# A change to a kernel

A Trainium2 kernel in Tile. Each change is traced through the code before it is run; then its result is given, and at the end why.

## The reference

~~~python
import jax, jax.numpy as jnp
from jax import lax
import numpy as np
D_MODEL = 1024
BATCH = 1
SEQ = 1024
DEPTH = 1
CONV_CH = D_MODEL
CONV_WIDTH = 31
N_HEADS = 16
HEAD_DIM = 64
ATTN_DIM = N_HEADS * HEAD_DIM
DILATION_GROUPS = ((128, 1), (512, 4), (2048, 16))
ATTN_BLOCK = 128
D_FF = 2816
FFN_CONV_WIDTH = 3
EPS = 1e-6
SPLITS = (2 * CONV_CH, 2 * CONV_CH + ATTN_DIM, 2 * CONV_CH + 2 * ATTN_DIM, 2 * CONV_CH + 3 * ATTN_DIM)
IN_COLS = 2 * CONV_CH + 3 * ATTN_DIM + 2 * D_MODEL
kernel_name = "hybrid_conformer_conv_dilated_attn_block"
def rms_norm(x, g):
    xf = x.astype(jnp.float32)
    xf = xf * lax.rsqrt(jnp.mean(xf * xf, axis=-1, keepdims=True) + EPS)
    return (xf * g.astype(jnp.float32)).astype(x.dtype)
def causal_depthwise_conv(u, w, b):
    width, ch = w.shape
    out = lax.conv_general_dilated(
        u, w[:, None, :].astype(u.dtype), window_strides=(1,), padding=[(width - 1, 0)],
        dimension_numbers=('NWC', 'WIO', 'NWC'), feature_group_count=ch)
    return out + b.astype(u.dtype)
def alibi_slopes(n_heads):
    return 2.0 ** (-8.0 * jnp.arange(1, n_heads + 1, dtype=jnp.float32) / n_heads)
def dilated_window_attention(q, k, v, slopes, window, dilation):
    B, S, H, Dh = q.shape
    n_back = window // dilation
    L = S // dilation
    nb = -(-L // ATTN_BLOCK)
    Lp = nb * ATTN_BLOCK
    def to_sub(t):
        t = t.reshape(B, L, dilation, H, Dh).transpose(0, 2, 1, 3, 4).reshape(B * dilation, L, H, Dh)
        t = jnp.pad(t, ((0, 0), (0, Lp - L), (0, 0), (0, 0)))
        return t.reshape(B * dilation, nb, ATTN_BLOCK, H, Dh)
    def with_prev(t):
        prev = jnp.pad(t, ((0, 0), (1, 0), (0, 0), (0, 0), (0, 0)))[:, :-1]
        return jnp.concatenate([prev, t], axis=2)
    qb = to_sub(q)
    kc = with_prev(to_sub(k))
    vc = with_prev(to_sub(v))
    scores = jnp.einsum('nbqhd,nbkhd->nbhqk', qb, kc)
    steps = (jnp.arange(ATTN_BLOCK)[:, None] + ATTN_BLOCK) - jnp.arange(2 * ATTN_BLOCK)[None, :]
    valid = (steps >= 0) & (steps <= n_back)
    first_block = (jnp.arange(nb) == 0)[:, None, None]
    prev_cols = (jnp.arange(2 * ATTN_BLOCK) < ATTN_BLOCK)[None, None, :]
    valid = valid[None] & ~(first_block & prev_cols)
    dist = (steps * dilation).astype(jnp.float32)
    scores = scores - slopes[:, None, None] * dist
    scores = jnp.where(valid[None, :, None], scores, -jnp.inf)
    m = jnp.max(scores, axis=-1, keepdims=True)
    p = jnp.exp(scores - m)
    den = jnp.sum(p, axis=-1)
    o = jnp.einsum('nbhqk,nbkhd->nbqhd', p, vc) / jnp.swapaxes(den, 2, 3)[..., None]
    lse = jnp.swapaxes(m[..., 0] + jnp.log(den), 2, 3)
    def from_sub(t):
        rest = t.shape[3:]
        t = t.reshape(B, dilation, Lp, *rest)[:, :, :L]
        return jnp.swapaxes(t, 1, 2).reshape(B, S, *rest)
    return from_sub(o), from_sub(lse)
def setup_inputs(seed: int = 0) -> dict:
    key = jax.random.key(seed)
    ks = jax.random.split(key, 18)
    f32 = jnp.float32
    def nrm(k, shape, scale):
        return jax.random.normal(k, shape, f32) * scale
    return {
        'x': nrm(ks[0], (BATCH, SEQ, D_MODEL), 1.0),
        'norm1_g': 1.0 + nrm(ks[1], (DEPTH, D_MODEL), 0.1),
        'w_in': nrm(ks[2], (DEPTH, D_MODEL, IN_COLS), D_MODEL ** -0.5),
        'gate_b': nrm(ks[3], (DEPTH, 2 * D_MODEL), 0.02),
        'conv_w': nrm(ks[4], (DEPTH, CONV_WIDTH, CONV_CH), CONV_WIDTH ** -0.5),
        'conv_b': nrm(ks[5], (DEPTH, CONV_CH), 0.02),
        'conv_norm_g': 1.0 + nrm(ks[6], (DEPTH, CONV_CH), 0.1),
        'w_conv_out': nrm(ks[7], (DEPTH, CONV_CH, D_MODEL), CONV_CH ** -0.5),
        'q_norm_g': 1.0 + nrm(ks[8], (DEPTH, HEAD_DIM), 0.1),
        'k_norm_g': 1.0 + nrm(ks[9], (DEPTH, HEAD_DIM), 0.1),
        'w_attn_out': nrm(ks[10], (DEPTH, ATTN_DIM, D_MODEL), ATTN_DIM ** -0.5),
        'w_out': nrm(ks[11], (DEPTH, D_MODEL, D_MODEL), D_MODEL ** -0.5),
        'norm2_g': 1.0 + nrm(ks[12], (DEPTH, D_MODEL), 0.1),
        'w_up': nrm(ks[13], (DEPTH, D_MODEL, 2 * D_FF), D_MODEL ** -0.5),
        'ffn_conv_w': nrm(ks[14], (DEPTH, FFN_CONV_WIDTH, 2 * D_FF), FFN_CONV_WIDTH ** -0.5),
        'ffn_conv_b': nrm(ks[15], (DEPTH, 2 * D_FF), 0.02),
        'w_down': nrm(ks[16], (DEPTH, D_FF, D_MODEL), D_FF ** -0.5),
    }
def reference(x, norm1_g, w_in, gate_b, conv_w, conv_b, conv_norm_g, w_conv_out,
              q_norm_g, k_norm_g, w_attn_out, w_out, norm2_g, w_up, ffn_conv_w,
              ffn_conv_b, w_down):
    B, S, _ = x.shape
    slopes = alibi_slopes(N_HEADS)
    for l in range(DEPTH):
        h = rms_norm(x, norm1_g[l])
        z = h @ w_in[l].astype(h.dtype)
        glu_in, q, k, v, gate_logits = jnp.split(z, SPLITS, axis=-1)
        a_val, a_gate = jnp.split(glu_in, 2, axis=-1)
        a = a_val * jax.nn.sigmoid(a_gate)
        a = causal_depthwise_conv(a, conv_w[l], conv_b[l])
        a = jax.nn.silu(rms_norm(a, conv_norm_g[l]))
        y_a = a @ w_conv_out[l].astype(a.dtype)
        q = rms_norm(q.reshape(B, S, N_HEADS, HEAD_DIM), q_norm_g[l]).astype(jnp.float32) * HEAD_DIM ** -0.5
        k = rms_norm(k.reshape(B, S, N_HEADS, HEAD_DIM), k_norm_g[l]).astype(jnp.float32)
        v = v.reshape(B, S, N_HEADS, HEAD_DIM).astype(jnp.float32)
        outs, lses = [], []
        for window, dilation in DILATION_GROUPS:
            o_g, lse_g = dilated_window_attention(q, k, v, slopes, window, dilation)
            outs.append(o_g)
            lses.append(lse_g)
        mix = jax.nn.softmax(jnp.stack(lses), axis=0)
        o = jnp.einsum('gbsh,gbshd->bshd', mix, jnp.stack(outs))
        o = o.astype(x.dtype).reshape(B, S, ATTN_DIM)
        y_b = o @ w_attn_out[l].astype(o.dtype)
        g = jax.nn.sigmoid(gate_logits + gate_b[l].astype(gate_logits.dtype))
        g_a, g_b = jnp.split(g, 2, axis=-1)
        x = x + (g_a * y_a + g_b * y_b) @ w_out[l].astype(x.dtype)
        h = rms_norm(x, norm2_g[l])
        u = causal_depthwise_conv(h @ w_up[l].astype(h.dtype), ffn_conv_w[l], ffn_conv_b[l])
        u_val, u_gate = jnp.split(u, 2, axis=-1)
        x = x + (jax.nn.silu(u_gate) * u_val) @ w_down[l].astype(x.dtype)
    return x
_drawn_inputs = setup_inputs
def setup_inputs(seed=0):
    import zlib
    import numpy as np
    out = dict(_drawn_inputs(seed))
    spreads = {}
    factors = {'gate_b': 8.0, 'conv_b': 4.126, 'q_norm_g': 4.121, 'k_norm_g': 3.58, 'ffn_conv_b': 4.043}
    for name, (base, spread) in spreads.items():
        noise = np.random.default_rng([zlib.crc32(name.encode()), seed]).standard_normal(out[name].shape)
        drawn = base * np.exp(spread * noise) if base else spread * noise
        out[name] = __import__('jax').numpy.asarray(drawn.astype(out[name].dtype))
    for name, factor in factors.items():
        out[name] = (out[name] * factor).astype(out[name].dtype)
    return out
~~~

## The kernel

This version passes the check below. Parts that the changes do not touch are left out, as marked.

~~~python
import itertools
from collections import deque
from contextlib import ExitStack
import numpy as np
import concourse.bass as bass
import concourse.bacc as bacc
import concourse.tile as tile
from concourse import mybir
from concourse.bass_utils import run_bass_kernel_spmd
from concourse.masks import make_identity
from concourse._compat import with_exitstack
F32 = mybir.dt.float32
F32R = mybir.dt.float32r
AF = mybir.ActivationFunctionType
ALU = mybir.AluOpType
AX = mybir.AxisListType
PSUM = bass.MemoryType.PSUM
DRAM = bass.MemoryType.DRAM
P = 128
D = 1024
T = 1024
KT = D // P
H = 16
DH = 64
DFF = 2816
FT = DFF // P
CW = 31
FW = 3
EPS = 1e-6
LAG = 2
WARM = 7
FRONT = (0, 1, 0, 0, 0, 0, 1, 1)
BEHIND = (0, 1, 0, 2, 2, 0, 1, 1)
BACK = 12
READ = 5
DEEP = 2
NEAR_END = 4
VALUES = 6
COPIES = (-1, 0, 1)
APART = (2, 3, 4, 5, 6)
# ... lines 41 to 47 stand in the diff
C_CB = C_CW + KT * CW
C_CG = C_CB + KT
C_GB = C_CG + KT
C_FW = C_GB + 2 * KT
C_FB = C_FW + 2 * FT * FW
C_QG = C_FB + 2 * FT
C_KG = C_QG + 1
C_N = C_KG + 1
@with_exitstack
def block_kernel(ctx: ExitStack, tc: tile.TileContext, x, xT, x0, g2, pack, mask,
                 w_first, w_ch, w_qkv, w_co, w_ao, w_o, w_up, w_down, out):
    nc = tc.nc
    act, dve, pool, pe, sp = nc.scalar, nc.vector, nc.gpsimd, nc.tensor, nc.sync
    cst = ctx.enter_context(tc.tile_pool(name="cst", bufs=1))
    wp = ctx.enter_context(tc.tile_pool(name="wp", bufs=1))
    psB = ctx.enter_context(tc.tile_pool(name="psB", bufs=4, space=PSUM))
    pairs_cm = tc.tile_pool(name="psA", bufs=2, space=PSUM)
    psA = [pairs_cm.__enter__()]
    dr = ctx.enter_context(tc.tile_pool(name="dr", bufs=1, space=DRAM))
    def big_ps(name):
        return psA[0].tile([P, T], F32, tag="A", name=name)
    def bank_ps(name):
        return psB.tile([P, 512], F32, tag="B", name=name)
    pk = cst.tile([P, C_N], F32, name="pk")
    ident = cst.tile([P, P], F32, name="ident")
    ones = cst.tile([P, P], F32, name="ones")
    mhalf = cst.tile([P, 8], F32, name="mhalf")
    few = cst.tile([P, 8], F32, name="few")
    qkg, warm = few[:, 0:1], few[:, 1:8]
    def split(hi, lo, src):
        act.activation(hi, src, AF.Copy)
        dve.tensor_tensor(out=lo, in0=src, in1=hi.bitcast(F32), op=ALU.subtract)
    def stage(src, name):
        raw = wp.tile([P, 1024], F32, tag="raw", bufs=4, name=f"raw_{name}")
        sp.dma_start(raw.rearrange("p (a b) -> p a b", a=src.shape[1]) if len(src.shape) == 3 else raw, src)
        return raw
# ... lines 84 to 88 left out
    def wpiece(src, name, raw=None):
        raw = stage(src, name) if raw is None else raw
# ... lines 91 to 107 left out
        for half in range(2):
# ... lines 109 to 111 left out
        half, c0 = tt // 4, (tt % 4) * P
# ... lines 113 to 131 left out
    dq, dk = ([dr.tile([P, 2, 4, T], F32R, name=f"{n}{i}") for i in range(2)] for n in ("dq", "dk"))
    dv = [dr.tile([T, 8, P], F32R, name=f"dv{i}") for i in range(2)]
    db12 = [dr.tile([P, 4, 512], F32R, name=f"db12_{i}") for i in range(2)]
    dgate = [dr.tile([P, T], F32, name=f"dgate{i}") for i in range(16)]
    da = dr.tile([P, KT, T], F32, name="da")
    dya = [dr.tile([P, T], F32, name=f"dya{i}") for i in range(8)]
    do_ = dr.tile([KT, 2, P, T], F32, name="do")
    dff = [dr.tile([P, T], F32, name=f"dff{i}") for i in range(FT)]
# ... lines 140 to 144 left out
    count = [0, 0, 0]
    marks = [0, 0]
    def ask_piece(hi, lo, src):
        pieces.append((hi, lo, src, count[2]))
        count[0] += 1
    half_done, highs = [], []
    def piece_low():
        while half_done:
            hi, lo, src = half_done.pop(0)
            dve.tensor_tensor(out=lo, in0=src, in1=hi.bitcast(F32), op=ALU.subtract)
            count[1] += 1
    def piece_high(age=0):
        if pieces and count[2] - pieces[0][3] >= age:
            hi, lo, src, _ = pieces.popleft()
            highs.append(act.activation(hi, src, AF.Copy))
            half_done.append((hi, lo, src))
# ... lines 161 to 164 left out
    def side_steps(hT, da, firsts, seconds):
# ... lines 166 to 174 left out
        def ask_conv(half, k):
# ... lines 176 to 178 left out
            marks[half] = count[0]
        def gate(c, half):
            def go(w):
# ... lines 182 to 189 left out
                for _ in range(KT - 1):
                    yield next(steps)
                next(steps)
# ... lines 193 to 196 left out
            uses.append((w_ch[16 + c], f"gt{c}", go))
        def conv_out(c, half):
            def go(w):
# ... lines 200 to 203 left out
                for _ in range(KT - 1):
                    yield next(steps)
                next(steps)
# ... lines 207 to 210 left out
            uses.append((w_co[c], f"co{c}", go))
        for half in (1, 0):
            for c in firsts:
                gate(c, half)
        for half in range(2):
# ... lines 216 to 226 left out
        for i, (_, n, go) in enumerate(uses):
            while len(got) < min(len(keys), keys.index(n) + 3):
# ... lines 229 to 232 left out
                got[keys[k]] = w, count[0]
# ... lines 234 to 236 left out
            while count[1] < need:
                one_piece()
            yield from go(w)
    def load_split(dst, src, half, name, ks=range(0, KT, 2)):
# ... lines 241 to 254 left out
    p1_cm = tc.tile_pool(name="ph1", bufs=1)
    p1 = p1_cm.__enter__()
    if True:
        def room(n, a):
            t = pT.tile([P, 2048], F32, tag=f"{n}{a}", name=f"room_{n}{a}")
            return [t[:, 0:1024], t[:, 1024:2048]]
        rooms = [t for n, a in (("t1", 0), ("t1", 1), ("t2", 0), ("t2", 1)) for t in room(n, a)]
        rooms4 = room("t4", 1)
        g1c = p1.tile([P, KT], F32, name="g1c")
        bias2 = p1.tile([P, KT], F32, name="bias2")
        xt_ = [[rooms4[i - 2] if i > 1 and not half else
                p1.tile([P, CW - 1 + T], F32, tag="apad", bufs=9, name=f"xT{half}_{i}") for i in range(4)]
               for half in range(2)]
        xts = [[t[:, 0 if i or half else KT :][:, 0:T].rearrange("p (a b) -> p a b", a=2) for i, t in enumerate(ts)]
# ... lines 269 to 275 left out
                sp.dma_start(of_piece(raw0, k)[:, c],
                             w_first[k].rearrange("p c -> (p c)").rearrange("(i p c) -> i p c", i=len(sides(k)), p=P)[i])
        for k in range(KT):
            if k:
                sp.dma_start(xk(0, k), xT[0, k])
            else:
                sp.dma_start(xt_[0][0][:, 0 : KT + 512], x0)
            first_weights(k)
        xn = [None] * 8
        def natural(tt):
            xn[tt] = rooms[tt - 2] if tt > 1 else p1.tile([P, CW - 1 + T], F32, tag="apad", bufs=9, name=f"xn_{tt}")[:, 0:T]
            return sp.dma_start(xn[tt], x[tt * P : (tt + 1) * P, :])
        for tt in range(4, 8):
            natural(tt)
        for i in range(4):
            sp.dma_start(xts[1][i], xT[1, 2 * i : 2 * i + 2].rearrange("k p t -> p k t"))
        for tt in range(2):
            natural(tt)
        pool.memset(ones, 1.0)
        make_identity(nc, ident)
        pool.memset(mhalf, -0.5)
        pool.tensor_copy(g1c, xt_[0][0][:, 0:KT])
        hT = hb_tiles(hb1, "hT")
        st1 = p1.tile([P, 2, 8], F32, name="st1")
        fr = p1.tile([P, 8], F32R, name="fr")
        ones_r = p1.tile([P, P], F32R, name="ones_r")
        def squares(tt):
            act.activation(xn[tt], xn[tt], AF.Square, accum_out=st1[:, 0, tt : tt + 1])
        def factors(half):
            c = slice(half * 4, half * 4 + 4)
            rstd_of(st1[:, 1, c], st1[:, 0, c], D, st1[:, 0, c])
        def spread(half):
            ps = bank_ps(f"psr_{half}")
            for i, dg in enumerate(dgs[half]):
                pe.matmul(ps, ones_r, dg, start=(i == 0), stop=(i == 1))
            return ps
# ... lines 312 to 318 stand in the diff
                                  in1=f.unsqueeze(2).to_broadcast([P, 4, P]), op=ALU.mult)
            dve.tensor_scalar(fr[:, c], st1[:, 1, c], 1.0, None, op0=ALU.mult)
            diagonal(dgs[half][0], fr[:, c].bitcast(F32))
            dve.tensor_tensor(out=st1[:, 1, c], in0=st1[:, 1, c], in1=fr[:, c].bitcast(F32), op=ALU.subtract)
            diagonal(dgs[half][1], st1[:, 1, c])
        rows = [None, None]
        def high(half, k, scale=None):
            kw = {} if scale is None else {"scale": scale}
            act.activation(hT[0][half][:, k, :], xk(half, k), AF.Copy, **kw)
        def raw_high(k):
            if k:
                high(0, k, g1c[:, k : k + 1])
            else:
                dve.tensor_scalar(hT[0][0][:, 0, :], xk(0, 0), xt_[0][0][:, 0:1], 1.0, op0=ALU.mult, op1=ALU.mult)
        def raw_low(k):
            dve.scalar_tensor_tensor(out=hT[1][0][:, k, :], in0=xk(0, k), scalar=g1c[:, k : k + 1],
                                     in1=hT[0][0][:, k, :].bitcast(F32), op0=ALU.mult, op1=ALU.subtract)
        def normed(half, k):
            dve.scalar_tensor_tensor(out=xk(half, k), in0=xk(half, k), scalar=g1c[:, k : k + 1],
                                     in1=rows[half], op0=ALU.mult, op1=ALU.mult)
        def low(half, k):
            return dve.tensor_tensor(out=hT[1][half][:, k, :], in0=xk(half, k), in1=hT[0][half][:, k, :].bitcast(F32),
                              op=ALU.subtract)
        wfirst = [[wp.tile([P, 1024], F32R, tag=t, bufs=4, name=f"{t}_gv{n}") for n in range(4)] for t in ("whi", "wlo")]
        def first_split(k):
            raw, hi, lo = (of_piece(t, k) for t in (raw0, *wfirst))
            for c in sides(k):
                act.activation(hi[:, c], raw[:, c], AF.Copy)
                dve.tensor_tensor(out=lo[:, c], in0=raw[:, c], in1=hi[:, c].bitcast(F32), op=ALU.subtract)
        glu0 = {}
        def pair(c, half, ks, passes, which):
            o = glu0[c, half][which]
            at = slice((2 * c + which) * P, (2 * c + which + 1) * P)
            for k in ks:
                for wa, ha in passes:
                    pe.matmul(o, of_piece(wfirst[wa], k)[:, at], hT[ha][half][:, k, :],
                              start=(k == 0 and (wa, ha) == (0, 0)), stop=(k == 7 and (wa, ha) == (1, 0)))
        apad = []
        turns = lambda t: t.rearrange("p (m s) -> p s m", s=2)
        def padded(c):
            a = p1.tile([P, CW - 1 + T], F32, tag="apad", bufs=9, name=f"apad_{c}")
            apad.append(a.rearrange("p (s m) -> p s m", s=2))
            pool.memset(apad[c][:, :, 0:15], 0.0)
        def gated(c, half, raw):
            if half == 0:
                padded(c)
            a = apad[c][:, :, 15 + half * 256 : 15 + half * 256 + 256]
            g, v = glu0.pop((c, half))
            sg = rooms[6 + half][:, c * 512 : c * 512 + 512]
            if raw:
                dve.tensor_tensor(out=sg, in0=g, in1=rows[half], op=ALU.mult)
                act.activation(sg, sg, AF.Sigmoid)
                dve.tensor_tensor(out=a, in0=turns(v), in1=turns(rows[half]), op=ALU.mult)
                dve.tensor_tensor(out=a, in0=a, in1=turns(sg), op=ALU.mult)
            else:
                act.activation(sg, g, AF.Sigmoid)
                dve.tensor_tensor(out=a, in0=turns(v), in1=turns(sg), op=ALU.mult)
        def banks(c, half, big):
            if big:
                t = big_ps(f"glu_{c}_{half}")
                glu0[c, half] = t[:, 0:512], t[:, 512:1024]
            else:
                glu0[c, half] = [bank_ps(f"glu{n}_{c}_{half}") for n in "gv"]
        ENG = mybir.EngineType
        HH, HL, LH = ((0, 0),), ((0, 1),), ((1, 0),)
        a, b = range(4), range(4, 8)
        with tc.manual_schedule(engines={ENG.Activation, ENG.DVE, ENG.PE}):
            early = bank_ps("early")
            for _ in range(WARM):
                pe.matmul(early[:, 0:P], ones, ones, start=True, stop=True)
            act.activation(bias2, ones[:, 0:KT], AF.Copy)
            act.activation(ones_r, ones, AF.Copy)
            for k in range(KT):
                raw_high(k)
                raw_low(k)
                first_split(k)
            for c in range(2):
                banks(c, 0, True)
            for tt in range(4, 8):
# ... lines 398 to 429 left out
            rows[0] = p1.tile([P, T], F32, tag="sqacc", bufs=1, name="rb")[:, 0:512]
            act.activation(rows[0], spread0, AF.Copy)
            pair(1, 1, b, HH + HL + LH, 0)
            glu0[1, 1].append(bank_ps("gluv_1_1"))
            pair(1, 1, range(8), HH + HL + LH, 1)
            for c in range(2):
                gated(c, 0, True)
            gated(0, 1, False)
            normed(0, 0)
            for k in range(KT):
                high(0, k)
                if k < 7:
                    normed(0, k + 1)
                settled1 = low(0, k)
                if k == 0:
                    w2 = [wpiece(w_ch[10], "g2", raw2[0])]
                elif k == 2:
                    w2.append(wpiece(w_ch[2], "v2", raw2[1]))
                elif k == 4:
                    gated(1, 1, False)
        behind_norm = ctx.enter_context(ExitStack())
        behind_norm.enter_context(tc.issue_after(settled1.ins))
        dve.tensor_tensor(out=qkg, in0=pk[:, C_QG : C_QG + 1], in1=pk[:, C_KG : C_KG + 1], op=ALU.mult)
        dve.tensor_scalar(qkg, qkg, DH ** -0.5, None, op0=ALU.mult)
        behind_norm.close()
        for i in range(2):
            spill(db12[i], hT[i][1][:, 0:4, :])
        sqacc = p1.tile([P, T], F32, tag="sqacc", bufs=1, name="sqacc")
        taps = pk[:, C_CW : C_CW + KT * CW].rearrange("p (c j) -> p c j", c=KT)
        both = p1.tile([P, KT, 16], F32, name="both")
        conv_acc = []
        def conv_steps():
            dve.tensor_copy(both[:, :, 0:1], taps[:, :, 0:1])
            dve.tensor_tensor(out=both[:, :, 1:16], in0=taps[:, :, 2:31:2], in1=taps[:, :, 1:30:2], op=ALU.add)
            dve.tensor_scalar(bias2, pk[:, C_CB : C_CB + KT], 2.0, None, op0=ALU.mult)
            made = {}
            def begin(c):
# ... lines 467 to 473 stand in the diff
                               scale=taps[:, c, 0:1])
                made[c] = [e, o, z]
            def tap(c, out_, src, i, w):
# ... lines 477 to 487 stand in the diff
                pool.tensor_tensor(out=o[:, 0:512], in0=o[:, 0:512], in1=o[:, 1:513], op=ALU.subtract)
                dve.tensor_tensor(out=acc[:, 512:], in0=s_, in1=acc[:, 0:512], op=ALU.subtract)
                yield
# ... lines 491 to 506 stand in the diff
                    yield from join(7)
                    squares(7)
                    add_squares(7)
# ... lines 510 to 521 stand in the diff
                s_ = bank_ps(f"conv_s_{c}")
                made[c].append(s_)
# ... lines 524 to 534 stand in the diff
                    if i == 9 and c:
                        add_squares(c - 1)
# ... lines 537 to 545 stand in the diff
                next(steps, None)
        def conv_factors():
            pss = bank_ps("pss")
            for tt in range(8):
                pe.matmul(pss[:, tt : tt + 1], sqacc[:, tt * P : (tt + 1) * P], ones[:, 0:1], start=True, stop=True)
            rs8 = p1.tile([P, 8], F32, name="crs8")
            cs8 = p1.tile([P, 8], F32, name="css8")
            rstd_of(rs8, pss[:, 0:8], D, cs8)
            return rs8
        def conv_spread(rs8):
            dgs = p1.tile([P, CW - 1 + T], F32, tag="apad", bufs=9, name="dgs")[:, 0:T].rearrange("p (a b) -> p a b", a=8)
            dve.tensor_tensor(out=dgs, in0=ident.unsqueeze(1).to_broadcast([P, 8, P]),
                              in1=rs8.unsqueeze(2).to_broadcast([P, 8, P]), op=ALU.mult)
            for tt in range(8):
                if tt % 4 == 0:
                    psr = bank_ps(f"psr_{tt}")
                pe.matmul(psr[:, (tt % 4) * P : (tt % 4 + 1) * P], ones, dgs[:, tt, :], start=True, stop=True)
                if tt % 4 == 3:
                    dve.tensor_copy(sqacc[:, (tt // 4) * 512 : (tt // 4) * 512 + 512], psr)
        def conv_result(c):
            ct = conv_acc[c]
            dve.tensor_tensor(out=ct, in0=ct, in1=sqacc, op=ALU.mult)
            ordered = conv_acc[c - 1] if c else p1.tile([P, CW - 1 + T], F32, tag="apad", bufs=9, name=f"ca_{c}")[:, 0:T]
            act.activation(turns(ordered), ct.rearrange("p (s m) -> p s m", s=2), AF.Silu,
                           scale=pk[:, C_CG + c : C_CG + c + 1])
            act.dma_start(da[:, c, :], ordered)
        left = [[hT[a][0][:, 4 * i : 4 * i + 4] for a in range(2)] for i in range(2)]
        b12 = [hT[a][1][:, 0:4] for a in range(2)]
        b22 = [hT[a][1][:, 4:8] for a in range(2)]
        sub, add = ALU.subtract, ALU.add
        tt_ = lambda o, a, b, op: dve.tensor_tensor(out=o, in0=a, in1=b, op=op)
        def token_sums(i):
            r11, r21, r12, r22 = (xts[half][2 * k + i] for half in range(2) for k in range(2))
            tt_(r11, r12, r11, sub)
            tt_(r12, r22, r12, sub)
            tt_(r22, r22, r11, sub)
        def token_form(n, i):
            src = xts[n == "t3" or n != "t1"][(n in ("t2", "t4")) * 2 + i]
            if n != "t3" and n not in form:
                form[n] = [pT.tile([P, 4, 512], F32R, tag=f"{n}{a}", name=f"g{n}{a}") for a in range(2)]
            dst = b12 if n == "t3" else form[n]
            split(*(t[:, 2 * i : 2 * i + 2] for t in dst), src)
        form = {}
        N = len(PAIRS)
        raws = [{} for _ in PAIRS]
        pw = [{} for _ in PAIRS]
        def load(n, which):
            raws[n][which] = stage(w_ch[PAIRS[n][which]], f"g{which}_{n}")
        def sums(n):
            v, g = raws[n][0], raws[n][1]
            s = raws[n][2] = wp.tile([P, 1024], F32, tag="raw", bufs=4, name=f"gs_{n}")
            (v0, v1), (g0, g1), (s0, s1) = ((t[:, 0:512], t[:, 512:]) for t in (v, g, s))
            tt_(s0, g0, g1, add)
            tt_(s1, s0, v0, sub)
            tt_(g0, v0, g0, sub)
            tt_(v1, v1, s1, sub)
        def parts(n, which, name):
            src = raws[n][which] if which != "s4" else raws[n][0][:, 512:]
            pw[n][name] = [four(t) for t in wsplit(src, f"{name}_{n}")]
        def pair_first(n):
            xz[n] = big_ps(f"gx_{n}")
            for i in range(2):
# ... lines 608 to 616 left out
        half_of = lambda c, half: apad[c][:, :, 15 + half * 256 : 15 + half * 256 + 256]
# ... lines 618 to 620 left out
        with tc.issue_after(settled1.ins), tc.manual_schedule(engines=hand):
# ... lines 622 to 646 left out
            pq = p1.tile([P, CW - 1 + T], F32, tag="apad", bufs=9, name="pq")
            c12, p5 = pq[:, 0:512], pq[:, 512:1024]
# ... lines 649 to 723 left out
        def qkv_head(ch, tt, ps):
# ... lines 725 to 734 left out
            act.activation(sq, ps, AF.Square)
# ... lines 736 to 741 left out
        def qkv_tail(ch, tt, qn):
            kind, g8 = ch % 3, ch // 3
            pt = psQ.tile([P, 512], F32, tag="T", bufs=1, name=f"qt_{ch}_{tt}")
# ... lines 745 to 769 left out
        def head_sums(n):
# ... lines 771 to 781 left out
            act.activation(sq, ps, AF.Square)
# ... lines 783 to 787 left out
                return
            psv = banks_[n].rearrange("p (h d) -> p h d", h=8)
            qn = norms_[n] = p1a.tile([P, 512], F32, tag="qn", bufs=3, name=f"qn_{n}")
            for h in range(8):
                act.activation(qn[:, h * DH : h * DH + DH], psv[:, h, :], AF.Copy, scale=sums_[n][:, h : h + 1])
        def head_turn(n):
            if n not in norms_:
                return
            (ch, tt), qn = divmod(n, 8), norms_[n]
            qkv_tail(ch, tt, qn)
        with tc.manual_schedule(engines=hand):
            wnow = [qkv_piece(0, j) for j in range(4)]
            for n in range(last):
                ch, tt = divmod(n, 8)
                kind, g8 = ch % 3, ch // 3
                if tt == 0 and n:
                    wnow = wnext
                if tt == 2 and ch < 5:
                    k2, g2_ = (ch + 1) % 3, (ch + 1) // 3
                    wqkv.append([stage(w_qkv[k2 * 2 + g2_, :, 2 * j : 2 * j + 2, :], f"qkv{ch + 1}_{j}") for j in range(4)])
                banks_[n] = psQ.tile([P, 512], F32, tag="Q", bufs=3, name=f"qkv_{ch}_{tt}")
                last_v = gemm_tok(banks_[n], hT, wnow, tt)
                if tt == 7 and ch < 5:
                    wnext = []
                    for j in range(3):
                        wnext.append(qkv_piece(ch + 1, j))
                    head_norm(n - 1)
                    conv(2)
                    wnext.append(qkv_piece(ch + 1, 3))
                    head_sums(n)
                else:
                    head_norm(n - 1)
                    conv(400 if n == TAIL_AT else CONV_V if kind == 2 else CONV_Q)
                    if n == TAIL_AT + 1:
                        rs8 = conv_factors()
                    if n == TAIL_AT + 2:
                        conv_spread(rs8)
                    head_sums(n)
                    if n > TAIL_AT + 2:
                        for c in range(4) if n == TAIL_AT + 3 else range(4, 8) if n == TAIL_AT + 4 else ():
                            conv_result(c)
                head_turn(n - 2)
        queued = []
        def head(h):
            hp, r, g8 = h // 2, (h % 2) * DH, h // 8
            q = p2.tile([P, T], F32R, tag="q", bufs=2, name=f"q_{h}")
            kk = p2.tile([P, 2, T], F32R, tag="kk", bufs=2, name=f"kk_{h}")
            m = p2.tile([P, 640], F32, tag="m", bufs=2, name=f"m_{h}")
            fetch(q, dq[g8].rearrange("p s c t -> (p s) c t")[2 * r : 2 * r + P, hp % 4, :])
            for s in range(2):
                fetch(kk[s:P:2], dk[g8][r : r + DH, :, hp % 4, :])
            queued[:] = [sp.dma_start(m, mask[h])]
            return q, kk[:, 0], kk[:, 1], m
        act.activation(warm, mhalf[:, 0:7], AF.Exp)
        p1a_cm.__exit__(None, None, None)
        p1_cm.__exit__(None, None, None)
        p2_cm = tc.tile_pool(name="ph2", bufs=1, reuse_waits="tile")
        p2 = p2_cm.__enter__()
        tiles = {0: head(0)}
    psQ_cm.__exit__(None, None, None)
    psH_cm = tc.tile_pool(name="psH", bufs=1, space=PSUM, reuse_waits="tile")
    psH = psH_cm.__enter__()
    p2b_cm = tc.tile_pool(name="ph2b", bufs=1, side="right", reuse_waits="tile")
    p2b = p2b_cm.__enter__()
    if True:
        gates = side_steps(hT, da, (), LATE)
        vals = {}
        laid = {}
        def ready2(tag, shape, dt, bufs, name):
            return laid.pop(tag) if tag in laid else p2b.tile(shape, dt, tag=tag, bufs=bufs, name=name)
        def values(h):
            v = p2b.tile([P, 8, P], F32R, tag="v", bufs=2, name=f"v_{h}")
            fetch(v, dv[h // 8].rearrange("(t p) h d -> p h t d", p=P)[:, h % 8])
            vf = p2b.tile([P, 4, P], F32R, tag="vf", bufs=2, name=f"vf_{h}")
            fetch(vf, dv[h // 8][0:512].rearrange("(j r) h d -> j h r d", r=4)[:, h % 8])
            vals[h] = v, vf
        lowest = lambda i: 0 if i < 4 else 3 if i == 4 else 4
        fourth_of = lambda t, r: t.rearrange("p (j r) -> p r j", r=4)[:, r]
        by_fourth = lambda t: t.rearrange("p (i a r) -> p i r a", r=4, a=32)
# ... lines 867 to 878 left out
        def score_bank(at, name):
            return (psH.tile([P, 512], F32, tag="S", name=name) if at % 2 else
                    psH.tile([P, T], F32, tag="A", name=name)[:, 0:512])
        def score(h, tiles, units):
            q, kh, kl, m = tiles
            made = []
            if units == ("far",):
                return score_far(h, m)
            s = score_bank(at_[0], f"s_{h}_{units[0]}")
# ... lines 888 to 890 left out
            for i in units:
# ... lines 892 to 897 left out
                made.append((s[:, c], m[:, 512 - c.stop + c.start : 512], *pts[h, i]))
            for sc, mc, pt, st in made:
                least(pt, sc, mc, st[:, 0:1])
            return [u[2:] for u in made]
        def score_far(h, m):
            s = psH.tile([P, T], F32, tag="A", name=f"s_{h}_far").rearrange("p (r a j) -> p r a j", r=4, a=2)
# ... lines 904 to 947 left out
        def flip(h, half, group):
# ... lines 949 to 954 left out
            if group == ("far",):
                for r in range(4):
                    turn(r, pts[h, "far", r][0])
                    uses.append((("far", r), slice(r * P, (r + 1) * P)))
                c = slice(0, 512)
            else:
                used = []
                for kt in group:
# ... lines 963 to 968 left out
                    uses.append(((kt, slice((q0 - 4 * half) * P, (q1 - 4 * half) * P)), cols))
                    used.append(cols)
# ... lines 971 to 999 left out
        def fill(n):
            for _ in range(n):
                next(gates, None)
        hb2, o_sums, o_highs, settled_o = [], [], [], []
        def o_fetch(half, k):
            cs = slice(half * 512, half * 512 + 512)
            part = lambda i: do_[k : k + 2, i, :, cs].rearrange("k p t -> p k t")
            raw = stage(part(0), f"o_{half}{k}").rearrange("p (a b) -> p a b", a=2)
            hi, lo = (oT[i][half][:, k : k + 2, :] for i in range(2))
            fetch(lo, part(1))
            return raw, hi, lo
        def o_step(new):
            if o_highs:
                raw, hi, lo = o_highs.pop()
                settled_o.append(dve.tensor_tensor(out=lo, in0=raw, in1=hi.bitcast(F32), op=ALU.subtract))
            if o_sums:
                raw, hi, lo = o_sums.pop()
                act.activation(hi, raw, AF.Copy)
                o_highs.append((raw, hi, lo))
            if new:
                raw, hi, lo = new.pop(0)
                dve.tensor_tensor(out=raw, in0=raw, in1=lo.bitcast(F32), op=ALU.add)
                o_sums.append((raw, hi, lo))
# ... lines 1023 to 1025 left out
        late, done = [], None
        for tag, n, dt, bufs in (("pf", 512, F32, 2), ("p7", 512, F32, 2), ("p6", 384, F32, 2), ("p45", 512, F32, 2),
                                 ("p3", 512, F32, 2), ("p2", 384, F32, 2), ("p1", 256, F32, 2), ("p0", 128, F32, 2),
# ... lines 1029 to 1031 left out
        with tc.manual_schedule(engines={ENG.Activation, ENG.DVE, ENG.PE, ENG.Pool}):
# ... lines 1033 to 1035 left out
            for at in range(len(slots) + BACK + 1):
                count[2] += 1
# ... lines 1038 to 1040 left out
                if cur is not None:
# ... lines 1042 to 1056 left out
                for n, soon in enumerate(COPIES):
                    if at == 0 and soon < 0 or cur is not None and (at - soon) % 8 == 0 and at - soon < len(slots):
                        by_residue((at - soon) // 8 if at else 0, n)
                flips = []
                if BACK <= at < len(slots) + BACK:
                    fh, fhalf, fn = slots[at - BACK]
                    if FLIPS[fhalf][fn]:
                        flips.append(flip(fh, fhalf, FLIPS[fhalf][fn]))
                pend.append(flips)
                while len(pend) > (DEEP if at < len(slots) + NEAR_END else 1):
                    for w in pend.pop(0):
                        done = weigh(*w) or done
                late = []
                if done is not None:
                    result(*done)
                    done = None
# ... lines 1073 to 1077 left out
                if cur is not None and half == 0:
# ... lines 1079 to 1082 left out
                if at == len(slots):
                    p2_cm.__exit__(None, None, None)
                    hb2.append(ctx.enter_context(tc.tile_pool(name="hb2a", bufs=1, reuse_waits="tile")))
# ... lines 1086 to 1089 left out
                if at == len(slots) + BACK - 4:
                    heads.append(o_fetch(0, KT - 2))
# ... lines 1092 to 1104 left out
    hb2.append(ctx.enter_context(tc.tile_pool(name="hb2b", bufs=1, reuse_waits="tile")))
# ... lines 1106 to 1109 left out
    if True:
        for a in range(2):
            oT[a].append(hb2_tile([P, KT, 512], F32R, f"hb{a}1", f"oT{a}1"))
# ... lines 1113 to 1121 left out
        def merge(c, w, half, between=None):
# ... lines 1123 to 1135 left out
            with ExitStack() as behind:
                if between is not None:
# ... lines 1138 to 1143 left out
        def wo_piece(j, i, behind=None):
# ... lines 1145 to 1149 left out
            if behind is not None:
# ... lines 1151 to 1162 left out
        with ExitStack() as behind:
            wo_first.append(wo_piece(0, 2, behind))
            merged = merge(7, ws[3], 1, lambda b: wo_first.append(wo_piece(0, 3, b)))
# ... lines 1166 to 1197 left out
        def transpose_raw(src, tt):
            th, c0 = tt // 4, (tt % 4) * P
            wide = big_ps(f"tq_{tt}") if tt < 6 else None
            for kh in range(2):
                ps = bank_ps(f"tq_{tt}_{kh}") if wide is None else wide[:, kh * 512 : kh * 512 + 512]
                for j in range(4):
                    pe.transpose(ps[:, j * P : (j + 1) * P], src[:, 2 * kh, j * P : (j + 1) * P], ident)
                if wide is None:
                    act.activation(raws[th][:, kh, :, c0 : c0 + P], ps.rearrange("p (a b) -> p a b", a=4), AF.Copy)
            if wide is not None:
# ... lines 1208 to 1220 left out
        def wo_add(j, tt, x2, ps):
            dve.tensor_tensor(out=x2[:, j], in0=ps, in1=x2[:, j], op=ALU.add)
            sp.dma_start(dx2[tt][:, j * 512 : j * 512 + 512], x2[:, j])
            act.activation(ps, x2[:, j], AF.Square, accum_out=ss2[:, tt, j : j + 1])
# ... lines 1225 to 1242 left out
        for tt in range(4):
# ... lines 1244 to 1246 left out
            tails.append((x2, tt))
# ... lines 1248 to 1285 left out
        sub, add = ALU.subtract, ALU.add
# ... lines 1287 to 1291 left out
        with tc.manual_schedule(engines={ENG.Activation, ENG.DVE, ENG.PE}):
# ... lines 1293 to 1382 left out
            u0 = hb2_tile([P, 4, T], F32, tag="hb00", name="u_0")
# ... lines 1384 to 1393 left out
    if True:
        def up_end(f, u):
            for part in range(2):
                src, acc = u[:, part], u[:, 2 + part]
                ci = part * FT + f
                w = lambda j: pk[:, C_FW + ci * FW + j : C_FW + ci * FW + j + 1]
                act.activation(acc, src, AF.Identity, bias=pk[:, C_FB + ci : C_FB + ci + 1], scale=w(2))
                for d in (1, 2):
                    dve.scalar_tensor_tensor(out=acc[:, d:], in0=src[:, : T - d], scalar=w(2 - d), in1=acc[:, d:],
# ... lines 1403 to 1407 left out
        def up_rest(f, xz, sw, gw, s4):
            u = hb2_tile([P, 4, T], F32, tag=f"hb{f % 2}0", name=f"u_{f}")
# ... lines 1410 to 1432 left out
        def wload(k, j, fs, pl):
            raw = pl.tile([P, G * 512], F32, tag="raw" if pl is wp else "wr", bufs=4,
# ... lines 1435 to 1439 left out
        for f in range(FT):
            if f == FT - 1:
                for a, fs in enumerate(groups[:2]):
                    e = hb2_tile([P, 4, 1024], F32R, tag=f"hb{a}1", name=f"early{a}")
                    rooms.append(e[:, 3])
                    rooms0.append(e[:, 0])
# ... lines 1446 to 1448 left out
                    early.append((e[:, 1], e[:, 2]))
# ... lines 1450 to 1452 left out
            with tc.issue_after(settled.ins), tc.issue_after(formed.ins):
# ... lines 1454 to 1457 left out
                if f == 1:
                    ready.append((xz2,) + up_sums(2, stage(w_up[2], "uv2")))
                elif 2 < f + 1 < FT:
                    v, w = up_weights(f + 1)
                    ready.append((up_first(f + 1, w),) + up_sums(f + 1, v))
        p4_cm.__exit__(None, None, None)
        p4r_cm.__exit__(None, None, None)
    with tc.tile_pool(name="ph5", bufs=1, reuse_waits="tile") as p5_:
# ... lines 1466 to 1469 left out
        def gload(k, half, fs, dst=None):
            raw = dst if dst is not None else p5_.tile([P, G * 512], F32, tag="gr", bufs=4, name=f"gr{k}{half}_{fs[0]}")
# ... lines 1472 to 1480 left out
        def mac(banks, g, w, nf, start, stop, only=None, cols=slice(0, 512)):
            (gh, gl), (wh, wl) = g, w
            for n in range(4) if only is None else only:
# ... lines 1484 to 1489 left out
        sub, add = ALU.subtract, ALU.add
# ... lines 1491 to 1499 left out
        for fs in groups:
            if fs not in groups[:2]:
                w = wload(0, 0, fs, wp)
            elif fs is groups[1]:
                rs11 = [residual(0, n, 0) for n in range(4)]
            with tc.issue_after((last_u if fs is groups[-2] else copied).ins) if fs in groups[2:] else ExitStack():
                g = early.pop(0) if early else gsplit(gload(0, 0, fs), f"b11_{fs[0]}")
                first2.append((g, rooms0 if fs is groups[0] else rooms if fs is groups[1] else wsplit(w, f"a11_{fs[0]}")))
            if fs is groups[1]:
# ... lines 1509 to 1516 left out
            elif fs is not groups[0]:
                mac(X, *first2[-1], len(fs), False, fs is groups[-1])
        def emit(o, half, n, j, cols=slice(0, 512), queue=sp):
# ... lines 1520 to 1529 left out
        def part(n, fs):
            a, b = fs[0] * 512, (fs[-1] + 1) * 512
            return kept[n][0][:, a:b] if b <= SP else kept[n][1][:, a - SP : b - SP]
        for fs in groups:
            s2, t2 = part("s2", fs), part("t2", fs)
            first, last = fs is groups[0], fs is groups[-1]
# ... lines 1536 to 1546 left out
        for fs in groups:
            s2, t2 = part("s2", fs), part("t2", fs)
            first, last = fs is groups[0], fs is groups[-1]
# ... lines 1550 to 1566 left out
        for fs in groups:
            s2, t2 = part("s2", fs), part("t2", fs)
            first, last = fs is groups[0], fs is groups[-1]
# ... lines 1570 to 1580 left out
            if fs in groups[-2:]:
                ends.append((p2, p4, len(fs), last))
# ... lines 1583 to 1598 left out
        for banks, cols, queue in ((X, left, act), ([None] * 3 + [Y[0]], right, sp)):
            for i, (p2, p4, nf, last) in enumerate(ends):
                mac(banks, *p4, nf, i == 0 and cols is right, last, [3], cols)
# ... lines 1602 to 1604 left out
def _mask():
    def logs(dist, left=None):
        cnt = ((dist <= 128).astype(np.int64) + ((dist % 4 == 0) & (dist <= 512)) + (dist % 16 == 0)) * (dist >= 0)
        if left is not None:
# ... lines 1609 to 1616 left out
def _layout(a):
# ... lines 1618 to 1621 left out
    per = lambda v: v.reshape(-1, P).T
    pack = np.concatenate([
        a["conv_w"][0].reshape(CW, KT, P).transpose(2, 1, 0).reshape(P, -1),
# ... lines 1625 to 1649 left out
def kernel(**inputs):
# ... lines 1651 to 1654 left out
    out = nc.dram_tensor("out", (T, D), F32, kind="ExternalOutput").ap()
# ... lines 1656 to 1658 left out
    return r.results[0]["out"].reshape(1, T, D)
~~~

## The check

Each version is built for the chip and then run in the instruction-level simulator with its race detector on. The run must end, and the outputs must be finite and agree with the reference within bounds. A version can fail by a data race, a semaphore race, a deadlock, NaN or inf, wrong values, a read of memory that it has not written, or a refusal by the build. The simulator fills memory that was never written with NaN and refuses most reads of bytes that still belong to an earlier tile. Tile gives a tile its slot at its first write; tiles of one tag take their slots in the order in which the code first writes them, while other ready work may be reordered; a deadlock over slots is found when the kernel is built.

## Change 1, to the kernel above

~~~diff
--- before.py
+++ after.py
@@ -41,7 +41,7 @@
 START = (1, 1, 1, 1, 0, 0, 0, 0, 0, 0, 0, 0)
 TAIL = (1, 1)
 LATE = (12, 13, 14, 15)
-CONV_Q, CONV_V, TAIL_AT = 6, 7, 41
+CONV_Q, CONV_V, TAIL_AT = 3, 4, 36
 GLU = (3, 4, 5, 6, 7)
 PAIRS = tuple((8 + c, c) for c in GLU) + tuple((16 + i, 17 + i) for i in range(0, 12, 2))
 C_CW = 0
@@ -312,7 +312,7 @@
         dgs = {}
         def diagonals(half):
             c = slice(4 * half, 4 * half + 4)
-            dgs[half] = [p1.tile([P, 527], F32R, tag="csum", bufs=2, name=f"dg_{half}")[:, 0:512],
+            dgs[half] = [p1.tile([P, 527], F32R, tag="csum", bufs=1, name=f"dg_{half}")[:, 0:512],
                          p1.tile([P, T], F32R, tag="sqacc", bufs=1, name=f"dgl_{half}")[:, 0:512]]
             def diagonal(out, f):
                 dve.tensor_tensor(out=out.rearrange("p (a b) -> p a b", a=4), in0=ident.unsqueeze(1).to_broadcast([P, 4, P]),
@@ -467,7 +467,7 @@
                 ze, zo = apad[c][:, 0], apad[c][:, 1]
                 e = bank_ps(f"conv_e_{c}")
                 o = p1.tile([P, 513], F32, tag="codd", bufs=2, name=f"codd_{c}")
-                z = p1.tile([P, 527], F32, tag="csum", bufs=2, name=f"csum_{c}")
+                z = p1.tile([P, 527], F32, tag="csum", bufs=1, name=f"csum_{c}")
                 pool.tensor_tensor(out=z, in0=ze, in1=zo, op=ALU.add)
                 act.activation(o, zo[:, 0:513], AF.Copy, scale=taps[:, c, 1:2])
                 act.activation(e, ze[:, 0:512], AF.Identity, bias=pk[:, C_CB + c : C_CB + c + 1],
@@ -477,11 +477,11 @@
                 dve.scalar_tensor_tensor(out=out_, in0=src[:, i : i + 512], scalar=w, in1=out_, op0=ALU.mult, op1=ALU.add)
             def odd(c, i):
                 o, zo = made[c][1], apad[c][:, 1]
-                part = p1.tile([P, 513], F32, tag="cpart", bufs=2, name=f"cpart_{c}_{i}")
+                part = p1.tile([P, 513], F32, tag="cpart", bufs=3, name=f"cpart_{c}_{i}")
                 act.activation(part, zo[:, i : i + 513], AF.Copy, scale=taps[:, c, 2 * i + 1 : 2 * i + 2])
                 pool.tensor_tensor(out=o, in0=o, in1=part, op=ALU.add)
             def join(c):
-                e, o, z, s_ = made[c]
+                e, o, _, s_ = made[c]
                 acc = p1.tile([P, CW - 1 + T], F32, tag="apad", bufs=9, name=f"cacc_{c}")[:, 0:T]
                 dve.tensor_tensor(out=acc[:, 0:512], in0=e, in1=o[:, 0:512], op=ALU.add)
                 yield
@@ -491,16 +491,18 @@
                 pool.tensor_tensor(out=acc[:, 512:], in0=acc[:, 512:], in1=o[:, 0:512], op=ALU.add)
                 conv_acc.append(acc)
             def squares(c):
-                acc, o, z = conv_acc[c], made[c][1], made[c][2]
+                acc, o = conv_acc[c], made[c][1]
                 if c == 0:
                     act.activation(sqacc, acc, AF.Square)
                 else:
                     act.activation(o[:, 0:512], acc[:, 0:512], AF.Square)
-                    act.activation(z[:, 0:512], acc[:, 512:], AF.Square)
+                    part = p1.tile([P, 513], F32, tag="cpart", bufs=3, name=f"csq_{c}")[:, 0:512]
+                    act.activation(part, acc[:, 512:], AF.Square)
+                    made[c].append(part)
             def add_squares(c):
                 if c:
                     pool.tensor_tensor(out=sqacc[:, 0:512], in0=sqacc[:, 0:512], in1=made[c][1][:, 0:512], op=ALU.add)
-                    pool.tensor_tensor(out=sqacc[:, 512:], in0=sqacc[:, 512:], in1=made[c][2][:, 0:512], op=ALU.add)
+                    pool.tensor_tensor(out=sqacc[:, 512:], in0=sqacc[:, 512:], in1=made[c][-1], op=ALU.add)
             begin(0)
             for c in range(9):
                 if c == 8:
@@ -510,12 +512,16 @@
                     return
                 e, o, z = made[c]
                 ze = apad[c][:, 0]
+                done = itertools.count()
                 odds = iter(range(1, 15))
+                def step():
+                    if next(done) % 2 == 0:
+                        for n in itertools.islice(odds, 1):
+                            odd(c, n)
                 even = lambda i: tap(c, e, ze, i, taps[:, c, 2 * i : 2 * i + 1])
                 for i in range(1, 4):
                     even(i)
-                    for n in itertools.islice(odds, i % 2):
-                        odd(c, n)
+                    step()
                     yield
                 if c:
                     yield from join(c - 1)
@@ -524,11 +530,11 @@
                 act.activation(s_, z[:, 0:512], AF.Identity, bias=bias2[:, c : c + 1], scale=both[:, c, 0:1])
                 for i in range(4, 16):
                     even(i)
-                    for n in itertools.islice(odds, 1):
-                        odd(c, n)
+                    step()
                     yield
                     if i > 4:
                         tap(c, s_, z, i - 4, both[:, c, i - 4 : i - 3])
+                        step()
                         yield
                     if i == 7 and c:
                         squares(c - 1)
@@ -537,9 +543,11 @@
                         del made[c - 1]
                 for i in range(12, 16):
                     tap(c, s_, z, i, both[:, c, i : i + 1])
+                    step()
                     if i == 12 and c < 7:
                         begin(c + 1)
                     yield
+                assert next(odds, None) is None
         steps = conv_steps()
         def conv(n):
             for _ in range(n):
~~~

### Trace

1. The hunks in order.
 - Hunk 1: `CONV_Q, CONV_V, TAIL_AT` go from `6, 7, 41` to `3, 4, 36`, which sets how many conv steps run per `n` and where the conv tail runs.
 - Hunk 2: `dg_{half}` in tag `csum` gets `bufs=1`.
 - Hunk 3: `csum_{c}` gets `bufs=1`.
 - Hunk 4: tag `cpart` goes to `bufs=3`, and `join` no longer names `z`.
 - Hunk 5: `squares` puts its second half in a `cpart` tile `csq_{c}`, appended to `made[c]`, and `add_squares` reads `made[c][-1]`.
 - Hunks 6 to 8: a `step()` helper issues one odd tap at every second call, with an assertion that all odds were issued.

2. Space. `csum` loses one [P, 527] fp32 slot, 2108 bytes per partition. `cpart` gains one [P, 513] slot, 2052 bytes. The pool does not grow on raw bytes, and rounding each slot up to 32 bytes gives 2112 against 2080. Space is closed.

3. Does one `csum` slot stall the two diagonals? For each half, DVE writes `dg`, then a subtract, then `dgl`. `dgl` is tagged `sqacc` with `bufs=1`, so its second tile already has to wait for the earlier half's spread matmuls, `pe.matmul(ps, ones_r, dg, start=(i == 0), stop=(i == 1))`. The new wait sits two DVE instructions earlier and needs the i=0 matmul of that same pair. Only a subtract into `st1` lies between, and the earlier spread does not read its result. No cycle is added.

4. Does one `csum` slot deadlock the conv? `begin(c + 1)` runs at i = 12 of the last loop, before the taps 13, 14 and 15 that still read `z` of chunk c. The Pool write of `z` for c+1 therefore waits for tap 15 on DVE. Those taps read only `s_`, `z` and `both`. The odd taps must also be placed. The `step()` calls number 3 (i = 1..3), 12 + 11 (i = 4..15) and 4, or 30 per chunk. Even call indices 0, 2, ..., 26 issue n = 1..14, so the fourteenth comes at index 26, which is i = 12, ahead of `begin(c + 1)`. No odd add queues behind the waiting Pool write, and index 28 finds the iterator empty. The assertion holds.

5. Can outside work between `begin(c + 1)` and tap 15 close a cycle? Chunk 0 has 30 yields and each later chunk 32, counting the two in `join`. `begin` falls at conv steps 27, 59, 91, ..., and tap 15 three steps later. Steps consumed are 23 in ch 0, 23 in ch 1 (46), 30 in ch 2 (76) and 23 in ch 3 (99). The left-out loop over `PAIRS` consumes 147 steps before these, so step 27 falls at its n = 2 and tap 15 at its n = 3. Steps 59 to 62 all fall in its n = 5. Steps 91 to 94 all fall in its n = 7. Step 123 falls in its n = 9, and steps 155, 187 and 219 fall here at n = 2, 13 and 22, each with its tap 15 one n later. At these three crossings the printed `head_norm` in between is Act work, and `head_turn(n - 2)` uses sums made before `begin`. The bodies of `head_sums` and `qkv_tail` are partly left out, so nothing is claimed about Pool use there; no printed line closes a cycle.

6. `made` and `cpart`. `e, o, z = made[c]` unpacks three items before `s_` is appended. `join(c - 1)` unpacks four, before `squares(c - 1)` appends the fifth. `made[c][-1]` in `add_squares` is therefore the `csq` view; for c = 0 both the append and the read are skipped. Between `squares` after i = 7 and `add_squares` after i = 9, call indices 10 to 13 occur, so two odd parts are written. With `csq` that makes three live tiles in three slots. The part at index 14 comes after `add_squares`. The final `squares(7)` and `add_squares(7)` are adjacent. Both operands of the Pool add are SBUF, which is legal; the Trainium skill's GPSIMD page only denies that engine PSUM. This closes.

7. `TAIL_AT` 36. n = 36 is ch 4, tt 4, so the `else` branch runs `conv(400 if n == TAIL_AT ...)`. Steps used before it: 147 in the loop over `PAIRS`, 99 through ch 3 and 12 for n = 32..35, or 258. The generator holds 30 + 7·32 + 2 = 256 yields, so all chunks are finished before the 400 call, and `conv_acc` has eight entries. n = 37 is tt 5 and calls `conv_factors()`; n = 38 is tt 6 and calls `conv_spread(rs8)`. `rs8` is bound by then.

8. Are all eight `conv_result` calls still reached? They come from this line, nested in the `else` branch:
 `for c in range(4) if n == TAIL_AT + 3 else range(4, 8) if n == TAIL_AT + 4 else ():`
 TAIL_AT + 3 is now 39, and `divmod(39, 8)` is (4, 7). The test `if tt == 7 and ch < 5:` is true there. That branch loads `wnext`, calls `head_norm`, `conv(2)` and `head_sums`, and has no `conv_result` call. So `conv_result(0)` to `conv_result(3)` are skipped. n = 40 is ch 5, tt 0; it takes the `else` branch and runs chunks 4 to 7 only. With TAIL_AT = 41 the two values were 44 and 45, both in ch 5, where the `else` branch always ran.

9. What depends on the skipped calls? The printed write of the DRAM tile is `act.dma_start(da[:, c, :], ordered)` inside `conv_result`. `da` is `dr.tile([P, KT, T], ...)` with KT = 8. Now only `da[:, 4:8, :]` is written. `da[:, 0:4, :]`, 4 × 1024 fp32 per partition, has no printed writer. `conv_result(4)` does take `conv_acc[3]` as its `ordered` buffer, which merely overwrites the unscaled chunk 3; it stores nothing to chunks 0..3.

10. Is `da` read in full? `gates = side_steps(hT, da, (), LATE)` passes it on, and `conv_out` consumes converted pieces over `KT` contraction steps (`for _ in range(KT - 1)` plus one). The exact load lines are left out, but the projection `a @ w_conv_out` contracts all 1024 channels and `da` is its only printed source. The load therefore has to read chunks 0..3, which nothing wrote. Had it been skipped, the projection would lack half its channels.

11. Weighing. The single `csum` slot and the `cpart` reuse hold on the printed lines. The skipped `conv_result(0..3)` is fixed by integer arithmetic and happens on every schedule. The expected first failure is the load of `da` from DRAM bytes never written, which the simulator holds as NaN. NaN spreading into the convolution branch is the same fault seen later. The forecast is a read of unwritten memory.

Verdict before the run: it reads memory that it has not written, or goes out of bounds (chance of passing: 4 in 100).

### Result

The version produced NaN or inf.

~~~text
NonfiniteError: da_98 has 131072 nan elements, 100%
~~~

## Trying a fix

Step 8 found it: at n = 39 the `tt == 7` branch skips `conv_result(0)` to `conv_result(3)`. The message's `da_98` is the tile `da`; 131072 = 128 × 2 × 512 elements, all NaN, likely one read of two unwritten chunks over half the tokens.

~~~diff
--- before.py
+++ after.py
@@ -833,5 +833,5 @@
                     head_sums(n)
                     if n > TAIL_AT + 2:
-                        for c in range(4) if n == TAIL_AT + 3 else range(4, 8) if n == TAIL_AT + 4 else ():
+                        for c in range(4) if n == TAIL_AT + 4 else range(4, 8) if n == TAIL_AT + 5 else ():
                             conv_result(c)
                 head_turn(n - 2)
~~~

The results now run at n = 40 and 41, both in ch 5 outside `tt == 7`, so all eight chunks of `da` are stored in the old order, before `p1` closes. The tail, factors and spread stay at 36, 37 and 38, all in the `else` branch. No tile or slot is added. The build already passed its deadlock test; a value fault hidden behind the NaN is the remaining risk, and looks small. Chance of passing: 90 in 100.

The patched version passed the check.

The run confirms that the check passes with the eight `conv_result` calls at n = 40 and 41; the patched version was not run on a chip. The patch cures the fault. The try says that no tile is added; for the `conv_result` calls that holds against the passing kernel only. Against the failing version, the restored `conv_result(0)` also makes `ca_0` in tag `apad`, and the restored calls carry their own dependencies. The failing version's build did not test these, but the patched version's build did. It gives up the results directly after `conv_spread`: chunks start one n later. The call loop could instead stand outside the `else`. That one read of two chunks over half the tokens failed is a guess at left-out lines, marked likely.

## Why change 1 failed

The rule that decides the case: work placed by an index in a static loop is issued only if the branch taken at that index contains the call. It comes from `if tt == 7 and ch < 5:` beside the `else` that holds the `conv_result` calls.

In the passing kernel, `TAIL_AT` = 41 put the two calls at n = 44 and 45, both in ch 5, where the `else` branch always runs.

A chip would be harmed too: the projection contracts 1024 channels, and 512 of them would come from whatever DRAM held. That is not run.

The trace in hindsight. The forecast was right on cause: step 8 decided it.

The class was missed: step 11 and the verdict forecast a read of unwritten memory, and the check reported NaN or inf. Step 11 did name NaN as the fill of those bytes, so the fault is the same.

Recounted, these hold: 30 `step()` calls, 30 and 32 yields, 256 in all, 258 steps asked for before n = 36, fourteenth odd at index 26, 2108 and 2052 bytes.

The failing version got past the build, so the slot deadlocks weighed in steps 3 to 5 did not occur there. Step 5 also leaned on left-out bodies. Step 10 inferred the load from left-out lines; the message fits it.

The patched version keeps the single `csum` slot, the `cpart` reuse, the `step()` helper and all three constants, and it passed. That supports steps 2 to 7 for these hunks together; none was tested alone.

To carry over. When a constant that places work in a static loop is changed, run `divmod` on every index derived from it and check that the branch taken at each still contains the call. Then check that every chunk of the DRAM tile it fills has a writer.
